# First projection unit of the gated recurrent branch started inside the norm phase, with the head loop rotated by one unit to match

A Trainium2 kernel in raw Bass, reviewed for correctness before it was run.

## The reference

~~~python
import jax
import jax.numpy as jnp
from jax import lax
import numpy as np
D_MODEL = 2048
BATCH = 1
SEQ = 512
DEPTH = 1
HG_WIDTH = 1024
HG_HEADS = 8
HG_HEAD_DIM = HG_WIDTH // HG_HEADS
HG_CHUNK = 32
RW_WIDTH = 1024
RW_HEAD_DIM = 64
RW_HEADS = RW_WIDTH // RW_HEAD_DIM
RW_DECAY_LORA = 64
RW_AAA_LORA = 64
RW_MV_LORA = 32
RW_GATE_LORA = 160
RW_SHIFT_WIDTH = 3 * RW_WIDTH + RW_DECAY_LORA + RW_AAA_LORA + RW_GATE_LORA
IN_WIDTH = 4 * HG_WIDTH + RW_SHIFT_WIDTH + 2 * D_MODEL
IN_SPLITS = (HG_WIDTH, 2 * HG_WIDTH, 3 * HG_WIDTH, 4 * HG_WIDTH,
             4 * HG_WIDTH + RW_SHIFT_WIDTH, 4 * HG_WIDTH + RW_SHIFT_WIDTH + D_MODEL)
RW_SPLITS = (RW_WIDTH, 2 * RW_WIDTH, 3 * RW_WIDTH, 3 * RW_WIDTH + RW_DECAY_LORA,
             3 * RW_WIDTH + RW_DECAY_LORA + RW_AAA_LORA)
N_GROUPS = 4
EXPERTS_PER_GROUP = 8
N_EXPERTS = N_GROUPS * EXPERTS_PER_GROUP
TOP_K_IN_GROUP = 2
D_EXPERT = 512
DISPATCH_BLOCK = 128
NORM_EPS = 1e-6
RW_GN_EPS = 64e-5
kernel_name = 'hybrid_hgrn2_rwkv7_hier_moe'
def rmsnorm(x, w):
    xf = x.astype(jnp.float32)
    y = xf * lax.rsqrt(jnp.mean(xf * xf, axis=-1, keepdims=True) + NORM_EPS)
    return (y * w.astype(jnp.float32)).astype(x.dtype)
def token_shift(z):
    return jnp.pad(z, ((0, 0), (1, 0), (0, 0)))[:, :-1]
def hgrn2_chunked(q, k, v, log_f):
    bsz, seqlen, nh, dk = q.shape
    dv = v.shape[-1]
    n_chunks = seqlen // HG_CHUNK
    def to_chunks(t):
        return t.reshape(bsz, n_chunks, HG_CHUNK, nh, t.shape[-1]).transpose(1, 0, 3, 2, 4)
    causal = jnp.tril(jnp.ones((HG_CHUNK, HG_CHUNK), dtype=bool))[:, :, None]
    def step(state, inp):
        qc, kc, vc, gc = inp
        b = jnp.cumsum(gc, axis=2)
        o_inter = jnp.einsum('bhtd,bhde->bhte', qc * jnp.exp(b), state)
        diff = b[:, :, :, None, :] - b[:, :, None, :, :]
        decay = jnp.exp(jnp.where(causal, diff, -jnp.inf))
        scores = jnp.einsum('bhtd,bhsd,bhtsd->bhts', qc, kc, decay)
        o_intra = jnp.einsum('bhts,bhse->bhte', scores, vc)
        b_last = b[:, :, -1, :]
        k_dec = kc * jnp.exp(b_last[:, :, None, :] - b)
        state = jnp.exp(b_last)[..., None] * state + jnp.einsum('bhsd,bhse->bhde', k_dec, vc)
        return state, o_inter + o_intra
    s0 = jnp.zeros((bsz, nh, dk, dv), jnp.float32)
    _, o = lax.scan(step, s0, (to_chunks(q), to_chunks(k), to_chunks(v), to_chunks(log_f)))
    return o.transpose(1, 0, 3, 2, 4).reshape(bsz, seqlen, nh, dv)
def hgrn2_branch(zq, zf, zi, zo, lb, onorm_w):
    bsz, seqlen, _ = zq.shape
    heads = lambda t: t.reshape(bsz, seqlen, HG_HEADS, HG_HEAD_DIM)
    q = jax.nn.silu(zq.astype(jnp.float32))
    f_gate = lb + (1.0 - lb) * jax.nn.sigmoid(zf.astype(jnp.float32))
    o = hgrn2_chunked(heads(q), heads(1.0 - f_gate), heads(zi.astype(jnp.float32)),
                      heads(jnp.log(f_gate)))
    o = rmsnorm(o, onorm_w).reshape(bsz, seqlen, HG_WIDTH)
    return (o * jax.nn.sigmoid(zo.astype(jnp.float32))).astype(zq.dtype)
def rwkv7_scan(r, log_w, k, v, a_vec, b_vec):
    bsz, seqlen, nh, hd = r.shape
    tm = lambda t: t.transpose(1, 0, 2, 3)
    def step(state, inp):
        rt, lwt, kt, vt, at, bt = inp
        sa = jnp.einsum('bhvk,bhk->bhv', state, at)
        state = (state * jnp.exp(lwt)[:, :, None, :] + sa[..., None] * bt[:, :, None, :]
                 + vt[..., None] * kt[:, :, None, :])
        return state, jnp.einsum('bhvk,bhk->bhv', state, rt)
    s0 = jnp.zeros((bsz, nh, hd, hd), jnp.float32)
    _, y = lax.scan(step, s0, (tm(r), tm(log_w), tm(k), tm(v), tm(a_vec), tm(b_vec)))
    return y.transpose(1, 0, 2, 3)
def rwkv7_branch(zs, mu, w0, w_up, a0, a_up, g_up, k_k, k_a, r_k, ln_w, ln_b, v_first, v_res):
    bsz, seqlen, _ = zs.shape
    f32 = jnp.float32
    heads = lambda t: t.reshape(bsz, seqlen, RW_HEADS, RW_HEAD_DIM)
    zs = zs + mu * (token_shift(zs) - zs)
    r, k, v, wd, ad, gd = jnp.split(zs, RW_SPLITS, axis=-1)
    log_w = -jnp.exp(-jax.nn.softplus(-(w0 + jnp.tanh(wd) @ w_up).astype(f32)) - 0.5)
    a = jax.nn.sigmoid((a0 + ad @ a_up).astype(f32))
    g = jax.nn.sigmoid(gd) @ g_up
    if v_res is None:
        v_first = v
    else:
        v0, v_down, v_up = v_res
        v = v + (v_first - v) * jax.nn.sigmoid(v0 + (v @ v_down) @ v_up)
    kk = heads((k * k_k).astype(f32))
    kk = kk * lax.rsqrt(jnp.maximum(jnp.sum(kk * kk, axis=-1, keepdims=True), 1e-12))
    a_h = heads(a)
    k_h = heads(k.astype(f32) * (1.0 + (a - 1.0) * k_a.astype(f32)))
    r_h = heads(r.astype(f32))
    v_h = heads(v.astype(f32))
    y = rwkv7_scan(r_h, heads(log_w), k_h, v_h, -kk, kk * a_h)
    mean = jnp.mean(y, axis=-1, keepdims=True)
    var = jnp.mean(jnp.square(y - mean), axis=-1, keepdims=True)
    y = ((y - mean) * lax.rsqrt(var + RW_GN_EPS) * ln_w.astype(f32).reshape(RW_HEADS, RW_HEAD_DIM)
         + ln_b.astype(f32).reshape(RW_HEADS, RW_HEAD_DIM))
    y = y + jnp.sum(r_h * k_h * r_k.astype(f32), axis=-1, keepdims=True) * v_h
    y = y.reshape(bsz, seqlen, RW_WIDTH) * g.astype(f32)
    return y.astype(zs.dtype), v_first
def hier_moe(h, wg_r, bg_r, we_r, be_r, w_gate, w_up, w_down):
    bsz, seqlen, d = h.shape
    n_tok = bsz * seqlen
    hf = h.reshape(n_tok, d)
    f32 = jnp.float32
    g_logits = (hf @ wg_r + bg_r).astype(f32)
    g_prob = jax.nn.softmax(g_logits, axis=-1)
    g_sel = jnp.argmax(g_logits, axis=-1)
    p_group = jnp.take_along_axis(g_prob, g_sel[:, None], axis=-1)
    e_logits = (hf @ we_r + be_r).astype(f32).reshape(n_tok, N_GROUPS, EXPERTS_PER_GROUP)
    e_logits = jnp.take_along_axis(e_logits, g_sel[:, None, None], axis=1)[:, 0]
    top_l, top_i = lax.top_k(e_logits, TOP_K_IN_GROUP)
    weights = p_group * jax.nn.softmax(top_l, axis=-1)
    expert_id = g_sel[:, None] * EXPERTS_PER_GROUP + top_i
    n_assign = n_tok * TOP_K_IN_GROUP
    eid = expert_id.reshape(n_assign).astype(jnp.int32)
    w_flat = weights.reshape(n_assign)
    tok = jnp.repeat(jnp.arange(n_tok, dtype=jnp.int32), TOP_K_IN_GROUP)
    counts = jnp.bincount(eid, length=N_EXPERTS)
    padded = ((counts + DISPATCH_BLOCK - 1) // DISPATCH_BLOCK) * DISPATCH_BLOCK
    pad_end = jnp.cumsum(padded)
    pad_start = pad_end - padded
    start = jnp.cumsum(counts) - counts
    order = jnp.argsort(eid)
    se = eid[order]
    dest = pad_start[se] + (jnp.arange(n_assign, dtype=jnp.int32) - start[se])
    n_slots = n_assign + N_EXPERTS * DISPATCH_BLOCK
    n_blocks = n_slots // DISPATCH_BLOCK
    buf_tok = jnp.full((n_slots,), n_tok, jnp.int32).at[dest].set(tok[order])
    buf_w = jnp.zeros((n_slots,), f32).at[dest].set(w_flat[order])
    blk_e = jnp.clip(jnp.searchsorted(pad_end, jnp.arange(n_blocks) * DISPATCH_BLOCK, side='right'),
                     0, N_EXPERTS - 1)
    hpad = jnp.concatenate([hf, jnp.zeros((1, d), hf.dtype)], axis=0)
    xs = hpad[buf_tok].reshape(n_blocks, DISPATCH_BLOCK, d)
    def expert_block(args):
        xb, e = args
        return (jax.nn.silu(xb @ w_gate[e]) * (xb @ w_up[e])) @ w_down[e]
    ys = lax.map(expert_block, (xs, blk_e)).reshape(n_slots, d)
    out = jax.ops.segment_sum(ys * buf_w[:, None], buf_tok, num_segments=n_tok + 1)[:n_tok]
    return out.astype(h.dtype).reshape(bsz, seqlen, d)
def setup_inputs(seed: int = 0) -> dict:
    key = jax.random.key(seed)
    ks = jax.random.split(key, 40)
    counter = [0]
    def nxt():
        counter[0] += 1
        return ks[counter[0] - 1]
    def normal(shape, scale):
        return scale * jax.random.normal(nxt(), shape, jnp.float32)
    def gain(shape):
        return 1.0 + normal(shape, 0.02)
    L = DEPTH
    D = D_MODEL
    return {
        'x': normal((BATCH, SEQ, D), 1.0),
        'norm_mix_w': gain((L, D)),
        'w_in': normal((L, D, IN_WIDTH), D ** -0.5),
        'hgrn_lb_raw': normal((L, HG_WIDTH), 0.5),
        'hgrn_onorm_w': gain((L, HG_HEAD_DIM)),
        'rw_mu': jax.random.uniform(nxt(), (L, RW_SHIFT_WIDTH), jnp.float32),
        'rw_w0': jax.random.uniform(nxt(), (L, RW_WIDTH), jnp.float32, -3.0, 1.0),
        'rw_w_up': normal((L, RW_DECAY_LORA, RW_WIDTH), 0.1),
        'rw_a0': normal((L, RW_WIDTH), 0.1),
        'rw_a_up': normal((L, RW_AAA_LORA, RW_WIDTH), 0.1),
        'rw_g_up': normal((L, RW_GATE_LORA, RW_WIDTH), RW_GATE_LORA ** -0.5),
        'rw_k_k': 0.85 + normal((L, RW_WIDTH), 0.05),
        'rw_k_a': 1.0 + normal((L, RW_WIDTH), 0.05),
        'rw_r_k': normal((L, RW_HEADS, RW_HEAD_DIM), 0.1),
        'rw_ln_w': gain((L, RW_WIDTH)),
        'rw_ln_b': normal((L, RW_WIDTH), 0.02),
        'rw_v0': normal((L - 1, RW_WIDTH), 0.1),
        'rw_v_down': normal((L - 1, RW_WIDTH, RW_MV_LORA), RW_WIDTH ** -0.5),
        'rw_v_up': normal((L - 1, RW_MV_LORA, RW_WIDTH), 0.1),
        'w_branch_hg': normal((L, HG_WIDTH, D), HG_WIDTH ** -0.5),
        'w_branch_rw': normal((L, RW_WIDTH, D), RW_WIDTH ** -0.5),
        'w_out': normal((L, D, D), D ** -0.5),
        'norm_ffn_w': gain((L, D)),
        'router_group_w': normal((L, D, N_GROUPS), D ** -0.5),
        'router_group_b': normal((L, N_GROUPS), 0.01),
        'router_expert_w': normal((L, D, N_EXPERTS), D ** -0.5),
        'router_expert_b': normal((L, N_EXPERTS), 0.01),
        'expert_w_gate': normal((L, N_EXPERTS, D, D_EXPERT), D ** -0.5),
        'expert_w_up': normal((L, N_EXPERTS, D, D_EXPERT), D ** -0.5),
        'expert_w_down': normal((L, N_EXPERTS, D_EXPERT, D), D_EXPERT ** -0.5),
        'final_norm_w': gain((D,)),
    }
def reference(x, norm_mix_w, w_in, hgrn_lb_raw, hgrn_onorm_w, rw_mu, rw_w0, rw_w_up, rw_a0,
              rw_a_up, rw_g_up, rw_k_k, rw_k_a, rw_r_k, rw_ln_w, rw_ln_b, rw_v0, rw_v_down,
              rw_v_up, w_branch_hg, w_branch_rw, w_out, norm_ffn_w, router_group_w,
              router_group_b, router_expert_w, router_expert_b, expert_w_gate, expert_w_up,
              expert_w_down, final_norm_w):
    lb_all = jnp.cumsum(jax.nn.softmax(hgrn_lb_raw.astype(jnp.float32), axis=0), axis=0)
    lb_all = lb_all - lb_all[:1]
    h = x
    v_first = None
    for l in range(DEPTH):
        xn = rmsnorm(h, norm_mix_w[l])
        z = xn @ w_in[l]
        zq, zf, zi, zo, zs, zga, zgb = jnp.split(z, IN_SPLITS, axis=-1)
        y_hg = hgrn2_branch(zq, zf, zi, zo, lb_all[l], hgrn_onorm_w[l])
        v_res = None if l == 0 else (rw_v0[l - 1], rw_v_down[l - 1], rw_v_up[l - 1])
        y_rw, v_first = rwkv7_branch(zs, rw_mu[l], rw_w0[l], rw_w_up[l], rw_a0[l], rw_a_up[l],
                                     rw_g_up[l], rw_k_k[l], rw_k_a[l], rw_r_k[l], rw_ln_w[l],
                                     rw_ln_b[l], v_first, v_res)
        merged = (jax.nn.sigmoid(zga) * (y_hg @ w_branch_hg[l])
                  + jax.nn.sigmoid(zgb) * (y_rw @ w_branch_rw[l]))
        h = h + merged @ w_out[l]
        hn = rmsnorm(h, norm_ffn_w[l])
        h = h + hier_moe(hn, router_group_w[l], router_group_b[l], router_expert_w[l],
                         router_expert_b[l], expert_w_gate[l], expert_w_up[l], expert_w_down[l])
    return rmsnorm(h, final_norm_w)
_drawn_inputs = setup_inputs
def setup_inputs(seed=0):
    import zlib
    import numpy as np
    out = dict(_drawn_inputs(seed))
    spreads = {}
    factors = {'hgrn_onorm_w': 17.974,
     'rw_k_k': 13.528,
     'rw_ln_w': 16.135,
     'rw_ln_b': 15.918,
     'router_group_b': 26.477,
     'router_expert_b': 16.82,
     'final_norm_w': 7.665,
     'norm_ffn_w': 3.724}
    for name, (base, spread) in spreads.items():
        noise = np.random.default_rng([zlib.crc32(name.encode()), seed]).standard_normal(out[name].shape)
        drawn = base * np.exp(spread * noise) if base else spread * noise
        out[name] = jnp.asarray(drawn.astype(out[name].dtype))
    for name, factor in factors.items():
        out[name] = (out[name] * factor).astype(out[name].dtype)
    return out
~~~

## The kernel before

This version passed the check below.

Parts that the change does not touch are left out, as marked.

~~~python
from contextlib import ExitStack
import numpy as np
import concourse.bass as bass
from concourse import mybir
ALU = mybir.AluOpType
ACT = mybir.ActivationFunctionType
F32 = mybir.dt.float32
F32R = mybir.dt.float32r
BF16 = mybir.dt.bfloat16
I32 = mybir.dt.int32
U32 = mybir.dt.uint32
AX_X = mybir.AxisListType.X
P = 128
D = 2048
T = 512
KT = D // P
TT = T // P
WIDTH = 1024
HEADS = WIDTH // P
HG_CHUNK = 32
RW_CHUNK = 64
RW_COL = 4 * WIDTH
LORA_COL = RW_COL + 3 * WIDTH
GATE_COL = LORA_COL + 288
N_GROUPS, PER_GROUP = 4, 8
N_EXPERTS = N_GROUPS * PER_GROUP
D_EXPERT = 512
SLOTS = 64
MAX_BLOCKS = 2 * T // SLOTS + N_EXPERTS
HG_GATES = 2
MIN_BLOCKS = 2 * T // SLOTS
TABLE_BLOCKS = MAX_BLOCKS + 4
NOWHERE = 1 << 20
N_COLUMNS = MAX_BLOCKS + 4
NORM_EPS = 1e-6
GN_EPS = 64e-5
PASSES = 3
CONST = {n: i for i, n in enumerate(
    ["ident", "ones", "block64", "causal", "prefix", "ramp", "mask64", "lower_step1", "step2_step4", "step8_step16",
     "step32_ident"])}
ROWS = {}
# ... lines 42 to 45 left out
N_ROWS = sum(k for _, k in ROWS.values())
# ... lines 47 to 66 left out
class Memory:
# ... lines 68 to 74 left out
    def sb(self, name, shape, dt=F32):
        return self.ctx.enter_context(self.nc.sbuf_tensor(name, shape, dt))
    def shared(self, *tiles):
        views = []
        for tile in tiles[:-1]:
            with ExitStack() as short:
                views.append(short.enter_context(self.nc.sbuf_tensor(*tile)))
        return views + [self.ctx.enter_context(self.nc.sbuf_tensor(*tiles[-1]))]
    def psum(self, name, shape, dt=F32):
        return self.ctx.enter_context(self.nc.psum_tensor(name, shape, dt))
    def sem(self, *names):
        s = [self.nc.alloc_semaphore(n) for n in names]
# ... lines 87 to 96 left out
def wait_apart(eng, passed, sem, value):
    eng.wait_ge(sem, value)
    eng.sem_inc(passed, 1)
def product(pe, out, w_hi, w_lo, x_hi, x_lo, first, last):
    pe.matmul(out, w_hi, x_hi, start=first, stop=False, skip_group_check=True)
    pe.matmul(out, w_hi, x_lo, start=False, stop=False, skip_group_check=True)
    return pe.matmul(out, w_lo, x_hi, start=False, stop=last, skip_group_check=True)
def dense_pass(pe, out, ring, slot, x_hi, x_lo, n):
    k, which = n // PASSES, n % PASSES
    w = ring["lo"][slot] if which == 2 else ring["hi"][slot]
# ... lines 107 to 118 left out
def ring_load(sp, ring, slot, m, src):
    wait_apart(sp, ring["passed"], ring["lo_done"], m + 1)
    sp.dma_start(ring["raw"][slot][:], src).then_inc(ring["raw_in"][slot], 16)
def ring_hi(act, ring, slot, m, turn):
    act.wait_ge(ring["raw_in"][slot], 16 * turn + 16)
    act.wait_ge(ring["unit_done"], m + 1)
    act.activation(ring["hi"][slot][:], ring["raw"][slot][:], ACT.Copy).then_inc(ring["hi_done"], 1)
def ring_lo(dve, ring, slot, m):
    dve.wait_ge(ring["hi_done"], m + 1)
    dve.tensor_tensor(ring["lo"][slot][:], ring["raw"][slot][:], ring["hi"][slot][:].bitcast(F32),
                      ALU.subtract).then_inc(ring["lo_done"], 1)
def ring_ready(pe, ring, m):
    pe.wait_ge(ring["lo_done"], m + 1 + ring["depth"])
def ring_used(eng, ring, m):
    eng.wait_ge(ring["unit_done"], m + 1 + ring["depth"])
def k_tiles(matrix):
    return matrix.rearrange("(k p) n -> p k n", p=P)
def phase_norm(nc, io, keep):
    with ExitStack() as ctx:
        mem = Memory(nc, ctx)
        x_sb = mem.sb("x_sb", [P, TT, D])
        sq = mem.sb("x_square", [P, D])
        rows = mem.sb("param_rows", [P, P])
        var, rstd, tmp = mem.sb("x_var", [P, TT]), mem.sb("x_rstd", [P, TT]), mem.sb("x_rstd_tmp", [P, TT])
        BANKS = 7
        tr = [mem.psum(f"x_tr{b}", [P, T]) for b in range(BANKS)]
        par_ps = mem.psum("param_ps", [P, P])
        x_in = [mem.sem(f"x_in{t}") for t in range(TT)]
        ring, w_first = keep["ring"], k_tiles(io["w_in"][0])
        rows_in, const_in, zeroed = mem.sem("rows_in", "const_in", "rows_zeroed")
        sq_done, ms_ready, act_o, dve_o = mem.sem("sq_done", "ms_ready", "norm_act_o", "norm_dve_o")
        scaled, turned, hi_done, lo_done = mem.sem("x_scaled", "x_turned", "xn_hi_done", "xn_lo_done")
        par_done, par_turned = mem.sem("par_done", "par_turned")
        block = ctx.enter_context(nc.Block(no_gpsimd_drain=True))
        @block.sync
        def _(sp):
            def load_x(t):
                sp.dma_start(x_sb[:, t, :], io["x"][0, t * P:(t + 1) * P, :]).then_inc(x_in[t], 16)
            load_x(0)
            load_x(1)
            sp.dma_start(keep["const"][:], io["square_constants"][:, 0:len(CONST), :]).then_inc(const_in, 16)
            sp.wait_ge(zeroed, 1)
            mu = io["rw_mu"][0]
            lists = [(ROWS["mu_r"][0], mu[0:24 * P].rearrange("(a b) -> a b", b=P), 24),
                     (ROWS["mu_wa"][0], mu[24 * P:26 * P].rearrange("(a b) -> a b", b=P), 2),
                     (ROWS["mu_g2"][0], mu[26 * P - 96:26 * P + 32].rearrange("(a b) -> a b", b=P), 1)]
            for name, key in (("w0", "rw_w0"), ("a0", "rw_a0"), ("k_k", "rw_k_k"), ("k_a", "rw_k_a"),
                              ("ln_w", "rw_ln_w"), ("ln_b", "rw_ln_b"), ("lb", "hgrn_lb_raw"),
                              ("onorm", "hgrn_onorm_w"), ("norm_mix", "norm_mix_w"), ("norm_ffn", "norm_ffn_w")):
                lists.append((ROWS[name][0], io[key][0].rearrange("(a b) -> a b", b=P), ROWS[name][1]))
            lists.append((ROWS["r_k"][0], io["rw_r_k"][0].rearrange("(a c) d -> a (c d)", c=2), 8))
            for first, src, n in lists:
                sp.dma_start(rows[first:first + n, :], src).then_inc(rows_in, 16)
            load_x(2)
            load_x(3)
            for u, first in enumerate((WIDTH, 0)):
                sp.dma_start(ring["raw"][u][:], w_first[:, :, first:first + P]).then_inc(ring["raw_in"][u], 16)
        @block.scalar
        def _(act):
            order = Order(act, act_o)
            for t in range(TT):
                act.wait_ge(x_in[t], 16)
                if t:
                    order.wait()
                order.done(act.activation(sq[:], x_sb[:, t, :], ACT.Square, accum_out=var[:, t:t + 1]))
                act.wait_ge(ms_ready, t + 1)
                act.activation(tmp[:, t:t + 1], rstd[:, t:t + 1], ACT.Sqrt).then_inc(sq_done, 1)
            act.wait_ge(ring["raw_in"][0], 16)
            act.activation(ring["hi"][0][:], ring["raw"][0][:], ACT.Copy).then_inc(ring["hi_done"], 1)
            act.wait_ge(par_done, 1)
            for k in range(KT):
                act.wait_ge(turned, (TT - 1) * min(BANKS, KT) + k + 1 if k < BANKS else TT * k + TT)
                w = keep["par"][:, ROWS["norm_mix"][0] + k:ROWS["norm_mix"][0] + k + 1]
                act.activation(keep["xn_hi"][:, k, :], tr[k % BANKS][:], ACT.Copy, scale=w).then_inc(hi_done, 1)
        @block.vector
        def _(dve):
            order = Order(dve, dve_o)
            dve.memset(rows[:], 0.0).then_inc(zeroed, 1)
            def tile(t):
                c = slice(t, t + 1)
                dve.wait_ge(act_o, t + 1)
                dve.tensor_scalar(rstd[:, c], var[:, c], 1.0 / D, NORM_EPS, ALU.mult, ALU.add).then_inc(ms_ready, 1)
                dve.wait_ge(sq_done, t + 1)
                order.done(dve.reciprocal(var[:, c], tmp[:, c]))
# ... lines 203 to 214 left out
            dve.wait_ge(par_turned, 1)
            dve.tensor_copy(keep["par"][:], par_ps[:]).then_inc(par_done, 1)
            tile(TT - 1)
            dve.wait_ge(par_done, 1)
            for k in range(KT):
                dve.wait_ge(hi_done, k + 1)
                w = keep["par"][:, ROWS["norm_mix"][0] + k:ROWS["norm_mix"][0] + k + 1]
                dve.scalar_tensor_tensor(keep["xn_lo"][:, k, :], tr[k % BANKS][:], w, keep["xn_hi"][:, k, :].bitcast(F32),
                                         ALU.mult, ALU.subtract).then_inc(lo_done, 1)
        @block.gpsimd
        def _(pool):
            pool.wait_ge(ring["hi_done"], 1)
            pool.tensor_tensor(ring["lo"][0][:], ring["raw"][0][:], ring["hi"][0][:].bitcast(F32),
                               ALU.subtract).then_inc(ring["lo_done"], 1)
        @block.tensor
        def _(pe):
            ident = keep["const"][:, CONST["ident"], :]
            pe.wait_ge(const_in, 16)
            pe.wait_ge(rows_in, 16 * 14)
            pe.transpose(par_ps[:], rows[:], ident).then_inc(par_turned, 1)
            def turn(t, k):
                pe.transpose(tr[k % BANKS][:, t * P:(t + 1) * P], x_sb[:, t, k * P:(k + 1) * P], ident).then_inc(turned, 1)
            for t in range(TT - 1):
                pe.wait_ge(scaled, t + 1)
                for k in range(BANKS):
                    turn(t, k)
            pe.wait_ge(scaled, TT)
            for k in range(BANKS):
                turn(TT - 1, k)
            for k in range(BANKS, KT):
                pe.wait_ge(lo_done, k - BANKS + 1)
                for t in range(TT):
                    turn(t, k)
def store_split(pool, io, y, row, split, count, stored):
    pool.tensor_copy(y[:, 1, :], y[:, 0, :].bitcast(F32)).then_inc(split, 1)
    wait_apart(pool, io["pool_waits"], split, count + 1)
    pool.tensor_tensor(y[:, 0, :], y[:, 0, :].bitcast(F32), y[:, 1, :].bitcast(F32), ALU.subtract).then_inc(split, 1)
    wait_apart(pool, io["pool_waits"], split, count + 2)
    pool.dma_start(io["y_split"][bass.ds(row, 1)].rearrange("a p c t -> p (a c) t"), y[:].bitcast(F32)).then_inc(stored, 16)
def branch_params(dve, keep):
    made = Order(dve, keep["const_made"])
    made.done(dve.tensor_scalar(keep["one_ka"][:], keep["par"][:, ROWS["k_a"][0]:ROWS["k_a"][0] + 8], -1.0, 1.0,
                          ALU.mult, ALU.add))
    e, one, lb, rest = (keep["lb"][:, j, :] for j in range(4))
    raw = keep["par"][:, ROWS["lb"][0]:ROWS["lb"][0] + HEADS]
    made.done(dve.tensor_tensor(e, raw, raw, ALU.subtract))
    made.wait()
    made.done(dve.tensor_scalar(e, e, 1.0, None, ALU.add))
# ... lines 263 to 272 left out
def phase_hgrn(nc, io, keep, block, sems):
    UNITS = 4 + HG_GATES
    MID = HG_CHUNK // 2 - 1
    PAIR = 2 * HG_CHUNK
    ACT_STEPS = 1
    w_in = k_tiles(io["w_in"][0])
    with ExitStack() as ctx:
# ... lines 280 to 327 left out
        def _(pool):
# ... lines 329 to 345 left out
            with pool.Fori(0, HEADS - 1) as i:
                head(i, False)
            head(HEADS - 1, True)
        @block.scalar
        def _(act):
            act.sem_inc(z_read[0], 1)
            act.wait_ge(const_ready, 2)
            def head(i, last):
                order = Order(act, act_o, ACT_STEPS * i)
                m = UNITS * i
                def sigmoid(u, out):
                    ring_used(act, ring, m + u)
                    return act.activation(out, z[u % 2][:], ACT.Sigmoid)
                def split(u):
                    ring_hi(act, ring, u % 2, m + u, UNITS // 2 * i + u // 2)
                for u in range(4 if last else UNITS):
                    if u != 2:
                        split(u + 1)
                    if u == 0:
                        sigmoid(u, tmp_f[:]).then_inc(z_read[0], 1)
                    elif u == 1:
                        sigmoid(u, tmp_q[:]).then_inc(q_sigmoid, 1)
                        act.wait_ge(f_ready, i + 1)
                        act.activation(logf[:], f_sb[:], ACT.Ln).then_inc(logf_ready, 1)
                        split(3)
                        act.wait_ge(decays_ready, i + 1)
                        act.activation(e_mid[:], dm[:], ACT.Exp)
# ... lines 373 to 380 left out
                    elif u == 2:
                        ring_used(act, ring, m + u)
                        act.activation(v_t[:], z[0][:], ACT.Copy).then_inc(z_read[0], 1)
                    elif u == 3:
                        act.wait_ge(turned, 2 * i + 1)
                        act.activation(v_tok[:], tr[0][:].rearrange("p (a b) -> p a b", b=P),
                                       ACT.Copy).then_inc(v_tok_ready, 1)
                        sigmoid(u, o_gate[:]).then_inc(z_read[1], 1)
                    else:
                        if u == UNITS - 1:
                            square(i)
                        act.wait_ge(gate_free, HG_GATES * i + u - 4 + 1)
                        sigmoid(u, gate[u % 2][:]).then_inc(z_read[u % 2], 1)
                if last:
                    square(i)
                act.wait_ge(mean_done, i + 1)
                order.done(act.activation(rs[:], mn_ps[:], ACT.Ln, bias=eps[:], scale=1.0 / P))
                order.wait()
                act.activation(rs[:], rs[:], ACT.Exp, scale=-0.5).then_inc(rs_ready, 1)
                assert order.n == ACT_STEPS, order.n
            def square(i):
                act.wait_ge(o_done, i + 1)
                act.activation(o_sq[:], o_ps[:], ACT.Square).then_inc(sq_ready, 1)
            with act.Fori(0, HEADS - 1) as i:
                head(i, False)
            head(HEADS - 1, True)
        @block.vector
        def _(dve):
            dve.sem_inc(ring["lo_done"], 2)
            dve.sem_inc(z_read[1], 1)
            branch_params(dve, keep)
            dve.wait_ge(const_ready, 2)
            mask = keep["const"][:, CONST["causal"], :].rearrange("p (a t) -> p a t", a=1).to_broadcast([P, TT, P])
            STEPS = 3
            def head(i, last):
                order = Order(dve, dve_o, STEPS * i)
                m = UNITS * i
                ring_lo(dve, ring, 1, m + 1)
                dve.wait_ge(z_read[0], UNITS // 2 * i + 2)
                dve.tensor_scalar(f_sb[:], tmp_f[:], keep["lb"][:, 3, bass.ds(i, 1)], keep["lb"][:, 2, bass.ds(i, 1)],
                                  ALU.mult, ALU.add).then_inc(f_ready, 1)
                dve.wait_ge(f_ready, i + 1)
                order.done(dve.tensor_scalar(k_sb[:], f_sb[:], -1.0, 1.0, ALU.mult, ALU.add))
                ring_lo(dve, ring, 0, m + 2)
                dve.wait_ge(q_sigmoid, i + 1)
                dve.tensor_tensor(q_sb[:], z[1][:], tmp_q[:], ALU.mult).then_inc(z_read[1], 1)
                dve.wait_ge(logf_ready, i + 1)
# ... lines 428 to 433 left out
                dve.tensor_tensor(chunks(dl, P), c[:, :, P - 1:P].to_broadcast([P, TT, P]), c,
                                  ALU.subtract).then_inc(decays_ready, 1)
                ring_lo(dve, ring, 1, m + 3)
                dve.wait_ge(z_read[1], UNITS // 2 * i + 2)
                dve.wait_ge(exps_ready, i + 1)
# ... lines 439 to 449 left out
                dve.tensor_copy(k_tok[:], tr[1][:].rearrange("p (a b) -> p a b", b=P)).then_inc(k_tok_ready, 1)
                ring_lo(dve, ring, 0, m + 4)
                dve.wait_ge(update_done, i + 1)
                u = u_ps[:].rearrange("p (a b) -> p a b", b=P)
                dve.tensor_copy(state[:, 0, :], u[:, 0, :]).then_inc(state_ready, 1)
                for t in range(1, TT - 1):
                    dve.wait_ge(state_ready, (TT - 1) * i + t)
                    dve.scalar_tensor_tensor(state[:, t, :], state[:, t - 1, :], g_last[:, t:t + 1], u[:, t, :], ALU.mult,
                                             ALU.add).then_inc(state_ready, 1)
                if not last:
                    ring_lo(dve, ring, 1, m + 5)
                    ring_lo(dve, ring, 0, m + 6)
                dve.wait_ge(rs_ready, i + 1)
                order.done(dve.tensor_tensor(o_sq[:], o_ps[:], rs[:], ALU.mult))
                order.wait()
                dve.wait_ge(y_free, i + 1)
                on = keep["par"][:, ROWS["onorm"][0]:ROWS["onorm"][0] + 1]
                dve.scalar_tensor_tensor(y[:, 0, :].bitcast(F32), o_sq[:], on, o_gate[:], ALU.mult, ALU.mult).then_inc(y_ready, 1)
                assert order.n == STEPS, order.n
            with dve.Fori(0, HEADS - 1) as i:
                head(i, False)
            head(HEADS - 1, True)
        @block.tensor
        def _(pe):
            pe.sem_inc(ring["unit_done"], 2)
            ident = keep["const"][:, CONST["ident"], :]
            def head(i, last):
                m = UNITS * i
                units = 4 if last else UNITS
                def dense(u, n):
                    if n == 0:
                        ring_ready(pe, ring, m + u)
                        pe.wait_ge(z_read[u % 2], UNITS // 2 * i + u // 2 + 1)
                    mm = dense_pass(pe, z[u % 2][:], ring, u % 2, keep["xn_hi"], keep["xn_lo"], n)
                    if n == PASSES * KT - 1:
                        mm.then_inc(ring["unit_done"], 1)
                at = [3 * PASSES * KT]
                def fill(upto):
                    for n in range(at[0], upto):
                        dense(n // (PASSES * KT), n % (PASSES * KT))
                    at[0] = upto
                for u in range(3):
                    for n in range(PASSES * KT):
                        dense(u, n)
                fill(at[0] + 14)
                tile = lambda t: slice(t * P, (t + 1) * P)
                pe.wait_ge(z_read[0], UNITS // 2 * i + 3)
                for t in range(TT):
                    mm = pe.transpose(tr[0][:, tile(t)], v_t[:, tile(t)], ident)
                mm.then_inc(turned, 1)
                pe.wait_ge(qk_ready, i + 1)
# ... lines 501 to 522 left out
                for t in range(TT):
                    pe.matmul(o_ps[:, tile(t)], v_tok[:, t, :], scores[:, t, :], start=(t == 0), stop=False, skip_group_check=True)
                fill(at[0] + 10)
                for t in range(1, TT):
                    pe.wait_ge(state_ready, (TT - 1) * i + t)
                    mm = pe.matmul(o_ps[:, tile(t)], state[:, t - 1, :], q_cum[:, tile(t)], start=False, stop=True,
                                   skip_group_check=True)
                mm.then_inc(o_done, 1)
                fill(units * PASSES * KT)
                pe.wait_ge(sq_ready, i + 1)
                pe.matmul(mn_ps[:], keep["const"][:, CONST["ones"], :], o_sq[:], start=True, stop=True).then_inc(mean_done, 1)
            with pe.Fori(0, HEADS - 1) as i:
                head(i, False)
            head(HEADS - 1, True)
def rwkv_early(mem, sems):
    early = {
        "zc": [mem.sb(f"rw_zc{u}", [P, T + 1]) for u in range(3)],
        "low": [mem.sb(f"rw_low{u}", [P, T]) for u in range(3)],
        "cum": mem.sb("rw_cum", [P, T]),
        "reset": mem.sb("rw_reset", [P, T], BF16), "eps": mem.sb("rw_eps", [P, 1]),
        "const_ready": sems.sem("rw_const_ready"),
# ... lines 544 to 547 left out
def phase_rwkv(nc, io, keep, block, sems, early):
    PAIRS = HEADS
    N_CHUNKS = T // RW_CHUNK
    LEVELS = (2, 4, 8, 16, 32)
    HALF = P // 2
    FIRST = 3 + 3
    UNITS = 3 + HG_GATES
    LAST_UNITS = 2 * HG_GATES
    BASE = (HEADS - 1) * (4 + HG_GATES) + 4
    TURN = BASE // 2
    HG_HALF = PASSES * KT // 2
    DECAY = float(np.exp(-0.5))
    DVE_STEPS = 27
    ACT_STEPS = 2
    w_in = k_tiles(io["w_in"][0])
    with ExitStack() as ctx:
# ... lines 564 to 573 left out
        QUADS = N_CHUNKS // 2
# ... lines 575 to 608 left out
        BEFORE = BASE + FIRST + UNITS * (PAIRS - 1) + LAST_UNITS
# ... lines 610 to 667 left out
        def _(act):
            act.sem_inc(y_rs, 1)
            act.wait_ge(const_ready, 2)
            def copy_out(m, u, slot):
                ring_used(act, ring, BASE + m)
                act.activation(zc[u][:, 1:T + 1], z[slot][:], ACT.Copy).then_inc(z_read[slot], 1)
            ring_hi(act, ring, 1, BASE + 1, TURN + 0)
            copy_out(0, 0, 0)
# ... lines 676 to 692 left out
            def pair(p, q, half, last):
                order = Order(act, act_o, ACT_STEPS * p)
                m = FIRST + UNITS * p
                first_gate = 0 if last else 3
                def split(u):
                    ring_hi(act, ring, (q + u) % 2, BASE + m + u, TURN + UNITS * half + (FIRST + UNITS * q + u) // 2)
                def read_out(u):
# ... lines 700 to 713 left out
                act.wait_ge(lora_done, 3 * p + 6)
                act.activation(g[:], twin[1][:, 0, :], ACT.Copy).then_inc(g_ready, 1)
                act.wait_ge(kk_max, p + 1)
                order.done(act.activation(sq[:], sq[:], ACT.Ln))
# ... lines 718 to 727 left out
                for i, rows in enumerate(halves):
                    act.activation(vu[rows, i:N_CHUNKS:2, :], twin[2][rows, 0, :].rearrange("p (q f) -> p q f", f=P),
                                   ACT.Copy).then_inc(tok_by_act, 1)
                act.wait_ge(tok_done, 3 * p + 2)
                act.activation(a_tok[:], twin[2][:, 1, :].rearrange("p (q f) -> p q f", f=P), ACT.Copy).then_inc(tok_by_act, 1)
                read_out(0)
                split(2)
                if last:
                    read_out(1)
                for lv in range(len(LEVELS)):
                    act.wait_ge(xtr_done, 5 * p + lv + 1)
                    act.activation(x_tr[:], twin[0][:, 0, :].rearrange("p (q s) -> p q s", s=P), ACT.Copy).then_inc(x_ready, 1)
                    if lv == 0 and not last:
                        read_out(1)
# ... lines 742 to 750 left out
                act.activation(akv[halves[1]], twin[0][halves[1], 0, :].rearrange("p (q h v) -> p q h v", h=2, v=HALF),
                               ACT.Copy).then_inc(tail_by_act, 1)
                act.wait_ge(a_inv_done, p + 1)
                act.activation(a_inv[:], head_major(twin[2]), ACT.Copy).then_inc(tail_by_act, 1)
                act.wait_ge(w_done, p + 1)
                act.activation(vu[halves[1], 0:N_CHUNKS:2, :], twin[1][halves[1], 1, :].rearrange("p (q f) -> p q f", f=P),
                               ACT.Copy).then_inc(tail_by_act, 1)
                if last:
                    merge_hi(act, keep, 1)
# ... lines 760 to 763 left out
                for h, rows in enumerate(halves):
                    act.activation(y_sb[rows, :], twin[2][rows, h, :], ACT.Copy).then_inc(y_copied, 1)
                act.wait_ge(y_centered, p + 1)
                act.activation(sq[:], y_mid[:], ACT.Square).then_inc(y_sq, 1)
# ... lines 768 to 939 left out
        def _(pe):
# ... lines 941 to 943 left out
            def whole_unit(m, slot, count):
                ring_ready(pe, ring, BASE + m)
                pe.wait_ge(z_read[slot], TURN + count)
                for n in range(PASSES * KT):
                    mm = dense_pass(pe, z[slot][:], ring, slot, keep["xn_hi"], keep["xn_lo"], n)
                mm.then_inc(ring["unit_done"], 1)
            for m in range(FIRST):
                whole_unit(m, m % 2, m // 2 + 1)
            pe.wait_ge(keep["hg_y_ready"], HEADS)
            def pair(p, q, half, last):
# ... lines 954 to 956 left out
                def hg_half(count):
                    for n in range(at_n[0] - total, min(at_n[0] - total + count, 2 * HG_HALF)):
                        merge_half(pe, keep, n // HG_HALF, n % HG_HALF)
                        at_n[0] += 1
                def dense(count):
                    for _ in range(min(count, total - at_n[0])):
                        u, n = at_n[0] // (PASSES * KT), at_n[0] % (PASSES * KT)
# ... lines 964 to 968 left out
                        if n == PASSES * KT - 1:
                            mm.then_inc(ring["unit_done"], 1)
                        at_n[0] += 1
                pe.wait_ge(lora_in, 64 * p + 64)
# ... lines 973 to 976 left out
                pe.matmul(twin[1][:, 0, :], w_g1[:], low[1][:], start=True, stop=False)
                pe.matmul(twin[1][:, 0, :], w_g2[:], low[2][:], start=False, stop=True).then_inc(lora_done, 1)
                dense(42)
                pe.wait_ge(kk_sq, p + 1)
# ... lines 981 to 1105 left out
def merge_hi(act, keep, f):
    ring = keep["ring"]
    m, slot = keep["ring_before"] + f, merge_slot(f)
    act.wait_ge(ring["raw_in"][slot], 16 * ((keep["ring_before"] + 1 - slot) // 2) + 32 * (f // 2 + 1))
    act.wait_ge(ring["unit_done"], m + 1)
    act.activation(ring["hi"][slot][:], ring["raw"][slot][:], ACT.Copy).then_inc(ring["hi_done"], 1)
def merge_half(pe, keep, f, n):
    ring, slot, k = keep["ring"], merge_slot(f), n // PASSES
# ... lines 1114 to 1120 left out
def phase_merge(nc, io, keep, block, sems):
    N_OUT = 4
    NB = D // N_OUT
    w_hg, w_rw = k_tiles(io["w_branch_hg"][0]), k_tiles(io["w_branch_rw"][0])
    w_out = k_tiles(io["w_out"][0])
    BEFORE = keep["ring_before"]
    with ExitStack() as ctx:
# ... lines 1128 to 1146 left out
        def _(sp):
            def load_weights(f, slot):
                wait_apart(sp, ring["passed"], ring["lo_done"], BEFORE + f + 1)
                cols = bass.ds(P * f, P)
                sp.dma_start(ring["raw"][slot][:, 0:half, :], w_hg[:, :, cols]).then_inc(ring["raw_in"][slot], 16)
                sp.dma_start(ring["raw"][slot][:, half:KT, :], w_rw[:, :, cols]).then_inc(ring["raw_in"][slot], 16)
            def load_out(n, slot):
                wait_apart(sp, ring["passed"], ring["lo_done"], BEFORE + KT + n + 1)
                for k in (0, 2):
                    sp.dma_start(tile4(ring["raw"][slot])[:, k:k + 2, :],
                                 w_out[:, 4 * (n % 4) + k:4 * (n % 4) + k + 2, NB * (n // 4):NB * (n // 4) + NB]
                                 ).then_inc(ring["raw_in"][slot], 16)
            def load_gates(f, q):
                src = io["gate"].rearrange("(b f) p t -> f p b t", b=2)[bass.ds(f, 1)].rearrange("a p b t -> p (a b) t")
                sp.dma_start(gates[q][:], src).then_inc(gates_in[q], 16)
            load_weights(0, merge_slot(0))
            load_weights(1, merge_slot(1))
            sp.wait_ge(ring["unit_done"], BEFORE + 2)
            sp.wait_ge(keep["hg_y_stored"], 16 * HEADS)
            rows = lambda first, last, part: io["y_split"][first:last, :, part, :].rearrange("a p t -> p a t")
# ... lines 1167 to 1195 left out
        def _(act):
            def hi(f, slot, turn):
                act.wait_ge(ring["raw_in"][slot], 16 * ((BEFORE + 1 - slot) // 2) + 32 * turn + 32)
                act.wait_ge(ring["unit_done"], BEFORE + f + 1)
                act.activation(ring["hi"][slot][:], ring["raw"][slot][:], ACT.Copy).then_inc(ring["hi_done"], 1)
            with act.Fori(0, half) as j:
                for q in range(2):
                    f = 2 * j + q
                    hi(f + 2, merge_slot(q), j + 1)
                    act.wait_ge(sum_ready, f + 1)
                    act.activation(one(m_hi, f), merged[:], ACT.Copy).then_inc(sum_hi, 1)
            act.sem_inc(squares, 1)
            for j in range(N_OUT):
# ... lines 1209 to 1245 left out
        def _(pe):
            def branch(f, q, slot, first):
                for k in range(first, KT):
# ... lines 1249 to 1252 left out
                    mm = product(pe, z[q][k // half], ring["hi"][slot][:, k, :], ring["lo"][slot][:, k, :], y_hi[:, k, :],
                                 y_lo[:, k, :], k % half == 0, k % half == half - 1)
                mm.then_inc(ring["unit_done"], 1)
            for f in range(2):
                branch(f, f, merge_slot(f), half)
# ... lines 1258 to 1263 left out
            for j in range(N_OUT):
                out = banks[j % 2]
                for kq in range(4):
# ... lines 1267 to 1283 left out
                    if kq < 3:
                        mm.then_inc(ring["unit_done"], 1)
                    else:
                        pe.wait_ge(group_done, 4 * j + 4)
# ... lines 1288 to 1371 left out
def phase_route(nc, io, keep, block, mem, sems):
    NL = N_GROUPS + N_EXPERTS
    PG, E = PER_GROUP, N_EXPERTS
    TC = 2 * TT
# ... lines 1376 to 1427 left out
    ROOT_DONE, EXP_RATIO_DONE, EXP_GROUPS_DONE = 1, 2, 3
    LG_DONE, RANK_DONE, FIRST_DONE, TABLE_DONE, EXPERT_DONE = 1, 2, 3, 4, 5
# ... lines 1430 to 1599 left out
    def _(act):
        def copy(k):
            act.wait_ge(turned, k + 1)
            if k >= 4:
                act.wait_ge(lgt_done, k // 2 - 1)
            act.activation(h_t[k % 4], turn_ps[k % 4], ACT.Copy).then_inc(h_t_ready, 1)
        copy(0)
        after(act, "var")
# ... lines 1608 to 1611 left out
        act.wait_ge(lgt_done, KT // 2)
        act.activation(lg_t[low, :], lgt_ps[low, :], ACT.Copy).then_inc(lgt_read, 1)
    def exps(act):
        after(act, "ratio")
# ... lines 1616 to 1619 left out
    def _(pe):
        ident, ones = keep["const"][:, CONST["ident"], :], keep["const"][:, CONST["ones"], :]
        h_ready = keep["h_ready"]
        def turn(i):
            if i >= 2:
                pe.wait_ge(h_t_ready, i - 1)
# ... lines 1626 to 1672 left out
def phase_experts(nc, io, keep, block, mem, sems):
    UNITS, PAIRS = 8, 4
    w_gate, w_up, w_down, pair_in, down_in = (keep[n] for n in ("w_gate", "w_up", "w_down", "pair_in", "down_in"))
    DC = D_EXPERT // P
    HALF_D = D // 2
# ... lines 1678 to 1720 left out
    def _(sp):
# ... lines 1722 to 1730 left out
        STATIC = N_EXPERTS - 2
# ... lines 1732 to 1748 left out
    def _(pool):
# ... lines 1750 to 1759 left out
        with pool.Fori(0, n_blocks, 2) as i:
# ... lines 1761 to 1764 left out
            for u in range(2):
# ... lines 1766 to 1769 left out
                pool.indirect_dma_start(io["ys"], bass.IndirectOffsetOnAxis(ap=y_idx[u][:], axis=0), y_sb[u], None,
                                        bounds_check=2 * T, oob_is_err=False).then_inc(y_stored, 16)
                wait_apart(pool, y_free, y_stored, 16 * b + 16)
    @block.scalar
    def _(act):
# ... lines 1775 to 1777 left out
        with act.Fori(0, n_blocks, 2) as i:
            for u in range(2):
# ... lines 1780 to 1782 left out
                act.wait_ge(h_turned, b + 1)
                act.activation(h_t, h_ps, ACT.Copy).then_inc(h_ready, 1)
                act.wait_ge(y_free, b + 1)
                for c in range(2):
                    act.wait_ge(down_done, 2 * b + c + 1)
                    for k, part in enumerate((low, high)):
                        f = HALF_D * k + D_EXPERT * c
                        act.activation(y_sb[u][:, f:f + D_EXPERT], down_ps[c][part, :], ACT.Copy).then_inc(y_read, 1)
    @block.tensor
    def _(pe):
# ... lines 1793 to 1911 left out
                                             ALU.mult).then_inc(finished, 1)
            for t in range(TT):
                add(t)
                if t:
                    norm(t - 1)
            norm(TT - 1)
def phase_trunk(nc, io, keep, trunk):
    with ExitStack() as ctx:
        mem, tiles = Memory(nc, ctx), Memory(nc, trunk)
        keep["z"] = [tiles.psum(f"in_z{b}", [P, T]) for b in range(2)]
        keep["z_read"] = mem.sem("in_z_read0", "in_z_read1")
        keep["mg_y_in"] = mem.sem("mg_y_in0", "mg_y_in1")
        for n in ("router_in", "router_ready", "const_made", "zero_ready"):
            keep[n] = mem.sem("rt_" + n)
        keep["pair_in"] = [mem.sem(f"ex_pair_in{n}a", f"ex_pair_in{n}b") for n in range(2)] + [[mem.sem(f"ex_pair_in{n}")] * 2 for n in (2, 3)]
        keep["down_in"] = [mem.sem(f"ex_down_in{n}") for n in range(D_EXPERT // P)]
        early = rwkv_early(tiles, mem)
        keep["low"] = early["low"]
        block = ctx.enter_context(nc.Block(no_gpsimd_drain=True))
# ... lines 1931 to 1950 left out
def build(nc, io):
    with ExitStack() as ctx:
# ... lines 1953 to 1959 left out
        io["y_split"] = nc.dram_tensor("scratch_y_split", (2 * HEADS, P, 2, T), F32).ap()
        keep["h_squares"] = mem.sb("h_squares", [P, TT, 4])
        keep["xn_hi"], keep["y_hi"], keep["h"] = mem.shared(("xn_hi", [P, KT, T], F32R), ("y_hi", [P, KT, T], F32R),
                                                            ("h", [P, TT, D], F32))
        with ExitStack() as first:
            moe_tiles(Memory(nc, first), keep)
        with ExitStack() as trunk:
            tiles = Memory(nc, trunk)
            keep["xn_lo"], keep["y_lo"] = tiles.shared(("xn_lo", [P, KT, T], F32R), ("y_lo", [P, KT, T], F32R))
            keep["ring"] = make_ring(tiles, "in", sems=mem)
            phase_norm(nc, io, keep)
            phase_trunk(nc, io, keep, trunk)
        phase_combine(nc, io, keep)
_INS = ["x", "norm_mix_w", "w_in", "hgrn_lb_raw", "hgrn_onorm_w", "rw_mu", "rw_w0", "rw_w_up", "rw_a0", "rw_a_up", "rw_g_up",
        "rw_k_k", "rw_k_a", "rw_r_k", "rw_ln_w", "rw_ln_b", "w_branch_hg", "w_branch_rw", "w_out", "norm_ffn_w",
        "router_group_w", "router_group_b", "router_expert_w", "router_expert_b", "expert_w_gate", "expert_w_up",
        "expert_w_down", "final_norm_w"]
def tensors(nc, arrays):
    io = {n: nc.dram_tensor(f"in_{n}_dram", a.shape, mybir.dt.from_np(a.dtype), kind="ExternalInput").ap()
          for n, a in arrays.items()}
    io["out"] = nc.dram_tensor("out_0_dram", (1, T, D), F32, kind="ExternalOutput").ap()
    for n, shape, dt in (("gate", (2 * KT, P, T), F32), ("y_hg", (HEADS, P, T), F32), ("y_rw", (HEADS, P, T), F32),
                         ("hn", (T, D), F32), ("slot_tok", (TABLE_BLOCKS * SLOTS, 1), U32),
                         ("ys", ((MAX_BLOCKS + 2) * SLOTS, D), F32)):
        io[n] = nc.dram_tensor(f"scratch_{n}", shape, dt).ap()
# ... lines 1985 to 1995 left out
~~~

## The change

The change lets TensorE begin the first dense unit of the projection while the norm phase still transposes x, instead of waiting for the next block. One PSUM bank goes from the transposes to `in_z0`. Each finished k tile of `xn_hi` and `xn_lo` is multiplied at once, and the low weight half follows at the end. Splitting of the second weight tile also moves into the norm phase, and each head of the HGRN loop ends with the next head's unit 0 and the split of its unit 1, so the engine streams stay in the same order.

~~~diff
--- before.py
+++ after.py
@@ -139,9 +139,9 @@
         x_sb = mem.sb("x_sb", [P, TT, D])
         sq = mem.sb("x_square", [P, D])
         rows = mem.sb("param_rows", [P, P])
         var, rstd, tmp = mem.sb("x_var", [P, TT]), mem.sb("x_rstd", [P, TT]), mem.sb("x_rstd_tmp", [P, TT])
-        BANKS = 7
+        BANKS = 6
         tr = [mem.psum(f"x_tr{b}", [P, T]) for b in range(BANKS)]
         par_ps = mem.psum("param_ps", [P, P])
         x_in = [mem.sem(f"x_in{t}") for t in range(TT)]
         ring, w_first = keep["ring"], k_tiles(io["w_in"][0])
@@ -153,10 +153,10 @@
         @block.sync
         def _(sp):
             def load_x(t):
                 sp.dma_start(x_sb[:, t, :], io["x"][0, t * P:(t + 1) * P, :]).then_inc(x_in[t], 16)
-            load_x(0)
-            load_x(1)
+            for t in range(TT):
+                load_x(t)
             sp.dma_start(keep["const"][:], io["square_constants"][:, 0:len(CONST), :]).then_inc(const_in, 16)
             sp.wait_ge(zeroed, 1)
             mu = io["rw_mu"][0]
             lists = [(ROWS["mu_r"][0], mu[0:24 * P].rearrange("(a b) -> a b", b=P), 24),
@@ -168,10 +168,8 @@
                 lists.append((ROWS[name][0], io[key][0].rearrange("(a b) -> a b", b=P), ROWS[name][1]))
             lists.append((ROWS["r_k"][0], io["rw_r_k"][0].rearrange("(a c) d -> a (c d)", c=2), 8))
             for first, src, n in lists:
                 sp.dma_start(rows[first:first + n, :], src).then_inc(rows_in, 16)
-            load_x(2)
-            load_x(3)
             for u, first in enumerate((WIDTH, 0)):
                 sp.dma_start(ring["raw"][u][:], w_first[:, :, first:first + P]).then_inc(ring["raw_in"][u], 16)
         @block.scalar
         def _(act):
@@ -189,8 +187,10 @@
             for k in range(KT):
                 act.wait_ge(turned, (TT - 1) * min(BANKS, KT) + k + 1 if k < BANKS else TT * k + TT)
                 w = keep["par"][:, ROWS["norm_mix"][0] + k:ROWS["norm_mix"][0] + k + 1]
                 act.activation(keep["xn_hi"][:, k, :], tr[k % BANKS][:], ACT.Copy, scale=w).then_inc(hi_done, 1)
+            act.wait_ge(ring["raw_in"][1], 16)
+            act.activation(ring["hi"][1][:], ring["raw"][1][:], ACT.Copy).then_inc(ring["hi_done"], 1)
         @block.vector
         def _(dve):
             order = Order(dve, dve_o)
             dve.memset(rows[:], 0.0).then_inc(zeroed, 1)
@@ -220,8 +220,9 @@
                 dve.wait_ge(hi_done, k + 1)
                 w = keep["par"][:, ROWS["norm_mix"][0] + k:ROWS["norm_mix"][0] + k + 1]
                 dve.scalar_tensor_tensor(keep["xn_lo"][:, k, :], tr[k % BANKS][:], w, keep["xn_hi"][:, k, :].bitcast(F32),
                                          ALU.mult, ALU.subtract).then_inc(lo_done, 1)
+            ring_lo(dve, ring, 1, 1)
         @block.gpsimd
         def _(pool):
             pool.wait_ge(ring["hi_done"], 1)
             pool.tensor_tensor(ring["lo"][0][:], ring["raw"][0][:], ring["hi"][0][:].bitcast(F32),
@@ -240,12 +241,22 @@
                     turn(t, k)
             pe.wait_ge(scaled, TT)
             for k in range(BANKS):
                 turn(TT - 1, k)
-            for k in range(BANKS, KT):
-                pe.wait_ge(lo_done, k - BANKS + 1)
-                for t in range(TT):
-                    turn(t, k)
+            first_z, x_hi, x_lo = keep["z"][0][:], keep["xn_hi"], keep["xn_lo"]
+            for k in range(KT):
+                pe.wait_ge(lo_done, k + 1)
+                if k + BANKS < KT:
+                    for t in range(TT):
+                        turn(t, k + BANKS)
+                pe.wait_ge(ring["hi_done"], 1)
+                pe.matmul(first_z, ring["hi"][0][:, k, :], x_hi[:, k, :], start=(k == 0), stop=False, skip_group_check=True)
+                pe.matmul(first_z, ring["hi"][0][:, k, :], x_lo[:, k, :], start=False, stop=False, skip_group_check=True)
+            pe.wait_ge(ring["lo_done"], 1)
+            for k in range(KT):
+                mm = pe.matmul(first_z, ring["lo"][0][:, k, :], x_hi[:, k, :], start=False, stop=(k == KT - 1),
+                               skip_group_check=True)
+            mm.then_inc(ring["unit_done"], 1)
 def store_split(pool, io, y, row, split, count, stored):
     pool.tensor_copy(y[:, 1, :], y[:, 0, :].bitcast(F32)).then_inc(split, 1)
     wait_apart(pool, io["pool_waits"], split, count + 1)
     pool.tensor_tensor(y[:, 0, :], y[:, 0, :].bitcast(F32), y[:, 1, :].bitcast(F32), ALU.subtract).then_inc(split, 1)
@@ -358,9 +369,9 @@
                     return act.activation(out, z[u % 2][:], ACT.Sigmoid)
                 def split(u):
                     ring_hi(act, ring, u % 2, m + u, UNITS // 2 * i + u // 2)
                 for u in range(4 if last else UNITS):
-                    if u != 2:
+                    if u not in (0, 2):
                         split(u + 1)
                     if u == 0:
                         sigmoid(u, tmp_f[:]).then_inc(z_read[0], 1)
                     elif u == 1:
@@ -396,8 +407,10 @@
                 act.wait_ge(mean_done, i + 1)
                 order.done(act.activation(rs[:], mn_ps[:], ACT.Ln, bias=eps[:], scale=1.0 / P))
                 order.wait()
                 act.activation(rs[:], rs[:], ACT.Exp, scale=-0.5).then_inc(rs_ready, 1)
+                if not last:
+                    split(UNITS + 1)
                 assert order.n == ACT_STEPS, order.n
             def square(i):
                 act.wait_ge(o_done, i + 1)
                 act.activation(o_sq[:], o_ps[:], ACT.Square).then_inc(sq_ready, 1)
@@ -414,9 +427,8 @@
             STEPS = 3
             def head(i, last):
                 order = Order(dve, dve_o, STEPS * i)
                 m = UNITS * i
-                ring_lo(dve, ring, 1, m + 1)
                 dve.wait_ge(z_read[0], UNITS // 2 * i + 2)
                 dve.tensor_scalar(f_sb[:], tmp_f[:], keep["lb"][:, 3, bass.ds(i, 1)], keep["lb"][:, 2, bass.ds(i, 1)],
                                   ALU.mult, ALU.add).then_inc(f_ready, 1)
                 dve.wait_ge(f_ready, i + 1)
@@ -464,8 +476,10 @@
                 order.wait()
                 dve.wait_ge(y_free, i + 1)
                 on = keep["par"][:, ROWS["onorm"][0]:ROWS["onorm"][0] + 1]
                 dve.scalar_tensor_tensor(y[:, 0, :].bitcast(F32), o_sq[:], on, o_gate[:], ALU.mult, ALU.mult).then_inc(y_ready, 1)
+                if not last:
+                    ring_lo(dve, ring, 1, m + UNITS + 1)
                 assert order.n == STEPS, order.n
             with dve.Fori(0, HEADS - 1) as i:
                 head(i, False)
             head(HEADS - 1, True)
@@ -487,9 +501,9 @@
                 def fill(upto):
                     for n in range(at[0], upto):
                         dense(n // (PASSES * KT), n % (PASSES * KT))
                     at[0] = upto
-                for u in range(3):
+                for u in range(1, 3):
                     for n in range(PASSES * KT):
                         dense(u, n)
                 fill(at[0] + 14)
                 tile = lambda t: slice(t * P, (t + 1) * P)
@@ -530,8 +544,11 @@
                 mm.then_inc(o_done, 1)
                 fill(units * PASSES * KT)
                 pe.wait_ge(sq_ready, i + 1)
                 pe.matmul(mn_ps[:], keep["const"][:, CONST["ones"], :], o_sq[:], start=True, stop=True).then_inc(mean_done, 1)
+                if not last:
+                    for n in range(PASSES * KT):
+                        dense(UNITS, n)
             with pe.Fori(0, HEADS - 1) as i:
                 head(i, False)
             head(HEADS - 1, True)
 def rwkv_early(mem, sems):
@@ -1917,9 +1934,9 @@
             norm(TT - 1)
 def phase_trunk(nc, io, keep, trunk):
     with ExitStack() as ctx:
         mem, tiles = Memory(nc, ctx), Memory(nc, trunk)
-        keep["z"] = [tiles.psum(f"in_z{b}", [P, T]) for b in range(2)]
+        keep["z"].append(tiles.psum("in_z1", [P, T]))
         keep["z_read"] = mem.sem("in_z_read0", "in_z_read1")
         keep["mg_y_in"] = mem.sem("mg_y_in0", "mg_y_in1")
         for n in ("router_in", "router_ready", "const_made", "zero_ready"):
             keep[n] = mem.sem("rt_" + n)
@@ -1966,8 +1983,9 @@
         with ExitStack() as trunk:
             tiles = Memory(nc, trunk)
             keep["xn_lo"], keep["y_lo"] = tiles.shared(("xn_lo", [P, KT, T], F32R), ("y_lo", [P, KT, T], F32R))
             keep["ring"] = make_ring(tiles, "in", sems=mem)
+            keep["z"] = [tiles.psum("in_z0", [P, T])]
             phase_norm(nc, io, keep)
             phase_trunk(nc, io, keep, trunk)
         phase_combine(nc, io, keep)
 _INS = ["x", "norm_mix_w", "w_in", "hgrn_lb_raw", "hgrn_onorm_w", "rw_mu", "rw_w0", "rw_w_up", "rw_a0", "rw_a_up", "rw_g_up",
~~~

## The check

The check is the build for the chip, then a run in the instruction-level simulator with its race detector on. The run must end, and the outputs must be finite and agree with the reference within bounds. The ways it can end:

A. it passes
B. a data race: two accesses to the same memory (SBUF, PSUM or DRAM) that nothing orders, a PSUM bank conflict among them
C. a semaphore race: a wait that different increments can meet, or an increment or clear that is not ordered with a wait and can change what the wait sees
D. deadlock or hang: instructions wait on each other for ever, whether the build finds the cycle, the simulator stops, or the run times out
E. NaN or inf turns up in an output or on the way
F. wrong values: finite, but they differ from the reference by more than the check allows
G. a read of memory that was never written or still holds another tile's data, or an access out of bounds
H. the build refuses the kernel: no space, an operand or instruction that the hardware rules do not allow, or a check of the builder such as low-precision accumulation
I. the chip stops the program with an error

## The review, before the run

**PSUM.** `in_z0` is now allocated before `phase_norm`. With six `x_tr` tiles and `par_ps` that makes eight banks. After the norm tiles are freed, `in_z1` takes another bank. The accumulation in `first_z` has one `start=(k == 0)`. The transposes between its matmuls go to other banks, so by the Trainium skill's "PSUM — Partial Sum Buffer" page they cannot clear its written bits. Safe.

**Transposes.** `turn(t, k + BANKS)` overwrites `tr[k % BANKS]` after `pe.wait_ge(lo_done, k + 1)`. That is DVE's last read of the bank, and DVE itself waited for ACT's `hi_done`. `turned` reaches 24 after the first six tiles and 4k+4 after tile k, as ACT expects. The same wait covers the matmul's reads of `xn_hi` and `xn_lo`. Safe.

**Weights, high half.** `ring["hi"][0]` is read after `pe.wait_ge(ring["hi_done"], 1)`. Only ACT increments `hi_done`, in order, so the value 1 means slot 0. Safe.

**Weights, low half.** `ring["lo"][0]` is written by GpSimd, which increments `ring["lo_done"]`. PE reads it after `pe.wait_ge(ring["lo_done"], 1)`. The same block now also has `ring_lo(dve, ring, 1, 1)`, where DVE writes `lo[1]` and increments the same `lo_done`.

- DVE waits for ring `hi_done >= 2`, which needs ACT's sixteen norm copies and `raw_in[1]`.
- ACT's copies need PE's transposes, and the last of these is issued at k = 9, before PE's `lo_done` wait.
- Nothing on that path waits for GpSimd. Its only wait is `hi_done >= 1`, and no instruction on ACT or DVE depends on its result.

So the two increments are unordered, and either one can take the semaphore from 0 to 1. If DVE's came first, PE would read `lo[0]` unfinished. GpSimd subtracts 2048 fp32 elements per partition; the skill's GPSIMD reference measures a two-input op of that size at about 4.5 µs. DVE still has sixteen 512-element passes to do, so GpSimd very likely wins in time and the values come out right. That is timing, not order. Before the change, DVE's first increment of `lo_done` came in the next block. Names such as `tok_by_act` and `tail_by_act` suggest that one counter per engine is the rule elsewhere. A `dve.wait_ge(ring["lo_done"], 1)` before the DVE subtraction would fix the order.

**Counts across the phases.**

- `lo_done` enters HGRN at 2 and becomes 4 with `dve.sem_inc(ring["lo_done"], 2)`. That equals m+3 for unit 1. Loads of units 2 and 3 wait for 3 and 4, and both need that increment.
- `unit_done` is 1 plus 2, so 3 for unit 0, which matches `ring_used`.

**Head loop.**

- The PE stream is unchanged apart from where the loop boundary falls. `dense(UNITS, n)` waits for `lo_done >= 6i+9` and `z_read[0] >= 3i+4`. These are the values the next head used for unit 0.
- `split(UNITS + 1)` uses slot 1 and turn 3i+3, and waits for `unit_done >= 6i+8`, which is unit 6i+5. Correct.
- `ring_lo(dve, ring, 1, m + UNITS + 1)` keeps `lo_done` in unit order. The last head skips all three additions, and head 6 has prepared its units 0 and 1.
- ACT's split follows the `Exp` that releases DVE, and the raw load needs only `lo` of unit 6i+5, so there is no cycle in the code shown.

**Inputs.** The x loads keep one semaphore per tile, and `rows_in` still counts 14 DMAs. Safe.

**Numerics.** The same three products are summed in a different order. Harmless.

**Least trust:** `pe.wait_ge(ring["lo_done"], 1)` in `phase_norm`, with increments from GpSimd and DVE that nothing orders. A detector that asks for order should report the wait itself. It could instead report the write and read of `lo[0]`, or accept the order it happened to see.

Chances: A 0.27, B 0.09, C 0.56, D 0.03, E 0.01, F 0.01, G 0.01, H 0.02, I 0.00.

Forecast: C

## The result

The version failed with a semaphore race.

~~~text
SemaphoreRace: DVE (I-227) increments semaphore 105:in_lo_done from 1 to 2 and is not ordered after PE (I-370)'s wait for it >= 1, which can be met by Pool (I-231) (incremented it to 1) and also by this update: on hardware the wait may pass after either.
~~~

## The repair

A later version passed the same check. Against the failing version:

~~~diff
--- before.py
+++ after.py
@@ -215,18 +215,19 @@
             dve.wait_ge(par_turned, 1)
             dve.tensor_copy(keep["par"][:], par_ps[:]).then_inc(par_done, 1)
             tile(TT - 1)
             dve.wait_ge(par_done, 1)
             for k in range(KT):
                 dve.wait_ge(hi_done, k + 1)
                 w = keep["par"][:, ROWS["norm_mix"][0] + k:ROWS["norm_mix"][0] + k + 1]
                 dve.scalar_tensor_tensor(keep["xn_lo"][:, k, :], tr[k % BANKS][:], w, keep["xn_hi"][:, k, :].bitcast(F32),
                                          ALU.mult, ALU.subtract).then_inc(lo_done, 1)
+            dve.wait_ge(ring["lo_done"], 1)
             ring_lo(dve, ring, 1, 1)
         @block.gpsimd
         def _(pool):
             pool.wait_ge(ring["hi_done"], 1)
             pool.tensor_tensor(ring["lo"][0][:], ring["raw"][0][:], ring["hi"][0][:].bitcast(F32),
                                ALU.subtract).then_inc(ring["lo_done"], 1)
         @block.tensor
         def _(pe):
             ident = keep["const"][:, CONST["ident"], :]
~~~

## Why

**The fault.** `ring["lo_done"]` (the tool's `in_lo_done`) has two incrementers inside `phase_norm` and one wait that means only one of them.

- GpSimd writes `ring["lo"][0]` and ends with `ALU.subtract).then_inc(ring["lo_done"], 1)`. It waits only for ring `hi_done` to reach 1.
- DVE, after its sixteen `xn_lo` instructions, runs the added `ring_lo(dve, ring, 1, 1)`. That waits for ring `hi_done` to reach 2, writes `ring["lo"][1]` and adds 1 to the same semaphore.
- PE runs the added `pe.wait_ge(ring["lo_done"], 1)` and then reads `ring["lo"][0][:, k, :]`.

PE needs GpSimd's increment, but the count does not say who made it. Both increments start from 0, and nothing makes DVE's come after GpSimd's. ACT's second ring `hi_done` increment needs PE's transposes, its own copies and `raw_in[1]`, and none of these waits for GpSimd. DVE could therefore raise the count to 1, and PE could read `lo[0]` before it is finished.

**The message.** In the simulated run GpSimd came first: "incremented it to 1". PE's wait could be met by that. Then DVE moved the count "from 1 to 2". The detector found that this update was not ordered after PE's wait and could also have met it. So the run itself took the harmless order, and the detector objected to the missing one.

Before the change both conditions were absent. The norm phase had no wait on ring `lo_done`, and DVE first touched that semaphore in the next block, with `dve.sem_inc(ring["lo_done"], 2)`. The change brought in the wait and the second incrementer together.

**The repair.** One line does it: `dve.wait_ge(ring["lo_done"], 1)` before `ring_lo(dve, ring, 1, 1)`. DVE has not incremented the semaphore at that point, so only GpSimd can meet this wait. DVE's increment is then always the second one, and in this block a count of 1 or more always means that `lo[0]` is finished.

PE's wait may still pass at a count of 2, because DVE is not made to wait for PE. That is harmless, since 2 now implies GpSimd's increment. The later version passed, so the detector accepts this order.

This is a cure and not a silencer: it adds the missing order between the two increments. It adds no cycle, because GpSimd waits only for ring `hi_done` at 1, which ACT reaches before its sixteen norm copies. The repair has no other line, so the bank count, the early matmuls, the moved x loads and the rotated head loop stand as they were.

**What stays open.** The failing run does not show output values. Two other cures would fit the code: a separate semaphore for GpSimd's half, with DVE's later `sem_inc` on `lo_done` raised by one to keep the counts, or a PE wait for 2, which both increments would have to meet. Neither was run.

## On a chip

Possibly, but probably seldom: if DVE's increment came first, PE could multiply an unfinished `lo[0]` and unit 0 could be wrong with nothing to report it. By the code, GpSimd may start after the first ring `hi_done` increment, while DVE must also wait for sixteen ACT copies. The Trainium skill's "GPSIMD Engine Reference" puts a two-input fp32 instruction of this size (2048 elements per partition) at about 4.5 µs, so timing favours the right order without guaranteeing it; no chip run is shown.

## The review in hindsight

The forecast was right, and for the reason the tool gives. The deciding step was to list every incrementer of ring `lo_done` in the norm block and then ask what holds DVE back: "So the two increments are unordered, and either one can take the semaphore from 0 to 1."

It traced DVE's path through `hi_done`, ACT's copies and PE's transposes and found no wait for GpSimd. It also kept likely timing apart from order ("That is timing, not order"), and the run bears this out: GpSimd did come first, and the version failed all the same. The fix it named, `dve.wait_ge(ring["lo_done"], 1)`, is the line of the repair.

One supporting argument is thin. That names such as `tok_by_act` "suggest that one counter per engine is the rule elsewhere" does not show that a shared counter is a fault: the repaired ring still shares one counter between GpSimd and DVE.

## What to carry to other kernels

When work is moved earlier across a block boundary, list for each shared semaphore every engine that now increments it in the same block as a wait. A wait for n identifies a producer only if no other increments can bring the count to n without that producer. If two engines share a counter and a wait means one of them, check what keeps the other's increment from meeting it; here the repair made the second engine wait for the first one's count before it added its own. A run in which the right engine came first does not show that the order is enforced.
